# A change to a kernel

A Trainium2 kernel in raw Bass. Each change is traced through the code before it is run; then its result is given, and at the end why.

## The inputs

From the reference program:

~~~python
D_MODEL = 1024
BATCH = 1
SEQ = 512
DEPTH = 2
EXPAND = 2
E_WIDTH = EXPAND * D_MODEL
CONV_W = 3
CHUNK = 128
SG_HEADS = 8
SG_HEAD_DIM = E_WIDTH // SG_HEADS
N_MIXERS = 2
N_A = (DEPTH + 1) // 2
N_B = DEPTH // 2
EPS = 1e-6
kernel_name = "hybrid_shortconv_gmlp_adaln_encoder"
_drawn_inputs = setup_inputs
def setup_inputs(seed: int = 0) -> dict:
    key = jax.random.key(seed)
    ks = jax.random.split(key, 16)
    f32 = jnp.float32
    D, E = D_MODEL, E_WIDTH
    x = jax.random.normal(ks[0], (BATCH, SEQ, D), f32)
    c = jax.random.normal(ks[1], (BATCH, D), f32)
    norm_g = 1.0 + 0.05 * jax.random.normal(ks[2], (DEPTH, D), f32)
    w_mod = 0.2 * D ** -0.5 * jax.random.normal(ks[3], (DEPTH, D, 3 * D), f32)
    b_mod = 0.02 * jax.random.normal(ks[4], (DEPTH, 3 * D), f32)
    a_w_in = D ** -0.5 * jax.random.normal(ks[5], (N_A, D, 4 * E), f32)
    a_w_conv = CONV_W ** -0.5 * jax.random.normal(ks[6], (N_A, E, CONV_W), f32)
    a_w_out = E ** -0.5 * jax.random.normal(ks[7], (N_A, E, D), f32)
    b_w_in = D ** -0.5 * jax.random.normal(ks[8], (N_B, D, 3 * E), f32)
    b_ln_g = 1.0 + 0.05 * jax.random.normal(ks[9], (N_B, E), f32)
    b_ln_b = 0.02 * jax.random.normal(ks[10], (N_B, E), f32)
    b_w_s = CHUNK ** -0.5 * jax.random.normal(ks[11], (N_B, SG_HEADS, CHUNK, CHUNK), f32)
    b_b_s = 1.0 + 0.1 * jax.random.normal(ks[12], (N_B, SG_HEADS, CHUNK), f32)
    b_w_out = E ** -0.5 * jax.random.normal(ks[13], (N_B, E, D), f32)
    final_g = 1.0 + 0.05 * jax.random.normal(ks[14], (D,), f32)
    return {"x": x, "c": c, "norm_g": norm_g, "w_mod": w_mod, "b_mod": b_mod,
            "a_w_in": a_w_in, "a_w_conv": a_w_conv, "a_w_out": a_w_out,
            "b_w_in": b_w_in, "b_ln_g": b_ln_g, "b_ln_b": b_ln_b,
            "b_w_s": b_w_s, "b_b_s": b_b_s, "b_w_out": b_w_out,
            "final_g": final_g}
def setup_inputs(seed=0):
    import zlib
    import numpy as np
    out = dict(_drawn_inputs(seed))
    spreads = {}
    factors = {'norm_g': 5.288, 'b_mod': 3.064, 'b_ln_g': 45.952, 'b_ln_b': 189.746, 'b_b_s': 23.921}
    for name, (base, spread) in spreads.items():
        noise = np.random.default_rng([zlib.crc32(name.encode()), seed]).standard_normal(out[name].shape)
        drawn = base * np.exp(spread * noise) if base else spread * noise
        out[name] = __import__('jax').numpy.asarray(drawn.astype(out[name].dtype))
    for name, factor in factors.items():
        out[name] = (out[name] * factor).astype(out[name].dtype)
    return out
~~~

## The kernel

This version passes the check below. Parts that the changes do not touch are left out, as marked.

~~~python
from contextlib import ExitStack
import numpy as np
import concourse.bass as bass
from concourse import mybir
F32 = mybir.dt.float32
F32R = mybir.dt.float32r
ACT = mybir.ActivationFunctionType
ALU = mybir.AluOpType
P = 128
D = 1024
S = 512
E = 2048
KD = D // P
KE = E // P
NCH = S // P
HALF = S // 2
EPS = 1e-6
SLOT = 1024
RING = 4
N_RSQRT = 6
# ... lines 21 to 30 stand in the diff
OFF = 6
PAIRS = KE // 2
DPAIRS = KD // 2
W_AOUT = 8
W_BV = W_AOUT + 4 * DPAIRS
# ... lines 36 to 48 stand in the diff
PER_STEP = 28
NTH = {}
for _g, _names in enumerate(ORDER):
# ... lines 52 to 68 left out
C_NORM = 0
C_BMOD = C_NORM + 2 * KD
# ... lines 71 to 73 left out
C_FG = C_LNB + KE
C_CONV = C_FG + KD
N_COL = C_CONV + 3 * KE
def build(nc, stream, xt, cols_d, wst_d, bs_d, out):
    ctx = ExitStack()
    with ctx:
        def sb(name, shape, dt=F32):
            return ctx.enter_context(nc.sbuf_tensor(name, shape, dt))
        def sem(name):
            return ctx.enter_context(nc.semaphore(name))
        base = (nc.sbuf_base + 31) // 32 * 32
        sb("arena", [P, 204 * 256])
        def at_kb(name, kb, shape, dt=F32):
            return nc.alloc_sbuf_tensor_at(name, shape, dt, offset=base + 1024 * kb)
        x_s = at_kb("x_s", 0, [P, KD, S])
        w_hi_s = at_kb("w_hi_s", 24, [P, RING, SLOT], F32R)
        w_lo_s = at_kb("w_lo_s", 40, [P, RING, SLOT], F32R)
# ... lines 91 to 96 stand in the diff
        s_hi = at_kb("s_hi", 92, [P, 4, 4, HALF], F32R)
        s_lo = at_kb("s_lo", 108, [P, 4, 4, HALF], F32R)
        s_f = at_kb("s_f", 108, [P, 4, 4, HALF])
        y32 = at_kb("y32", 124, [P, KE, S])
# ... lines 101 to 117 left out
        h_hi = at_kb("h_hi", 60, [P, KD, S], F32R)
        h_lo = at_kb("h_lo", 76, [P, KD, S], F32R)
        raw = at_kb("raw", 156, [P, RING, SLOT])
        tmp = at_kb("tmp", 176, [P, 4, S])
        work = at_kb("work", 184, [P, 2, S])
        ssum = at_kb("ssum", 196, [P, S])
        cols = sb("cols", [P, N_COL])
        silu_c = sb("silu_c", [P, KD])
        mod = sb("mod", [P, 6 * KD])
        amp = sb("amp", [P, 2 * KD])
# ... lines 128 to 134 left out
        ones = sb("ones", [P, P])
# ... lines 136 to 139 left out
        pp = [ctx.enter_context(nc.psum_tensor(f"pp{b}", [P, S], F32)) for b in range(4)]
        p_aux = ctx.enter_context(nc.psum_tensor("p_aux", [P, 4, S], F32))
        p_small, p_rstd = p_aux[:, 0, :], p_aux[:, 1, :]
# ... lines 143 to 146 left out
        landed = [sem(f"landed{j}") for j in range(RING)]
        consumed = sem("consumed")
        hi_cut = sem("hi_cut")
        blocks = sem("blocks")
        cols_in, x_in, ws_in, bs_in = sem("cols_in"), [sem(f"x_in{k}") for k in range(4)], sem("ws_in"), sem("bs_in")
        consts = sem("consts")
        sc_ready = sem("sc_ready")
        acc_used = sem("acc_used")
# ... lines 155 to 167 stand in the diff
        cg_ready, xh_used, sz_ready, bg_used = sem("cg_ready"), sem("xh_used"), sem("sz_ready"), sem("bg_used")
        y_cut = sem("y_cut")
        x_updated = sem("x_updated")
        v_gelu, v_cut = sem("v_gelu"), sem("v_cut")
        u_gelu = sem("u_gelu")
        vn_cut, sv_done, sv_used = sem("vn_cut"), sem("sv_done"), sem("sv_used")
        z_silu = sem("z_silu")
        out_ready, out_sent = sem("out_ready"), sem("out_sent")
        dve_step = sem("dve_step")
        s_sum, s_hi_cut, s_cut = sem("s_sum"), sem("s_hi_cut"), sem("s_cut")
        neg, lo_begun = sem("neg"), sem("lo_begun")
        b11_hi, b11_cut, b2_in = sem("b11_hi"), sem("b11_cut"), [sem(f"b2_in{par}") for par in range(2)]
        t_sum, t_hi_cut, t_cut = sem("t_sum"), sem("t_hi_cut"), sem("t_cut")
        prod, copied, c_sum = sem("prod"), sem("copied"), sem("c_sum")
        conv_in, conv_mid, z_done, y_made, y_hi_cut = (sem(n) for n in ("conv_in", "conv_mid", "z_done", "y_made",
                                                                       "y_hi_cut"))
# ... lines 184 to 191 stand in the diff
            return x_sq[:, k, :]
        def pair_nth(i, g):
# ... lines 194 to 198 left out
        def of_slot(i, g, before):
            return 32 * i + 16 * (g // 2 - 1 + before)
# ... lines 201 to 206 left out
        p_half = [p_rstd, p_pair[0]]
        free_at_start = {"act": [u_gelu, z_silu], "pe": [sv_done, blocks],
                         "dve": [y_cut, x_updated, v_cut]}
# ... lines 210 to 224 stand in the diff
                sp.dma_start(raw[:, j, :], stream[q, :, :]).then_inc(landed[j], 16)
            def pair_used(i, g):
                sp.wait_ge(t_sum, of_pair(i, g, 3, 3))
                sp.wait_ge(b11_cut, of_pair(i, g, 1, 1))
                sp.wait_ge(b2_in[g % 2], of_slot(i, g, 0))
            def load_mod(i, half):
                if i > 1 or half:
                    sp.wait_ge(m_used, 2 * i + half - 2)
# ... lines 233 to 239 stand in the diff
                for g in range(2, 6 if i < PAIRS - 1 else 4):
                    pair_used(i, g - 2)
# ... lines 242 to 302 left out
            sp.wait_ge(out_sent, 16 * KD)
        @block.gpsimd
        def _(pool):
            pool.memset(ident[:, :], 0.0).then_inc(consts, 1)
            pool.memset(ones[:, :], 1.0).then_inc(consts, 1)
            pool.wait_ge(consts, 2)
            pool.affine_select(out=ident[:, :], in_=ident[:, :], compare_op=ALU.not_equal, fill=1.0, base=0,
# ... lines 310 to 337 stand in the diff
                            pool.wait_ge(neg, of_pair(i, g, 1, 1))
                            pool.sem_inc(lo_begun, 1)
                            pool.dma_start(wl[par][:, B_2:B_11].bitcast(F32), raw[:, 2 * par + 1, :],
                                           accum_op=ALU.add).then_inc(b2_in[par], 16)
# ... lines 342 to 346 left out
        def _(act):
            for s in free_at_start["act"]:
                act.sem_inc(s, FREE)
            act.sem_inc(copied, OFF)
            def cut_hi(w, slot, land, first=False, to=w_hi):
                act.wait_ge(landed[slot[1]], land)
                if not first:
# ... lines 354 to 364 stand in the diff
                    act.activation(staged(layer, k, at), staged(layer, k, at), ACT.Identity,
                                   scale=amp[:, KD * layer + k:KD * layer + k + 1],
# ... lines 367 to 372 stand in the diff
                act.wait_ge(x_in[k // 2], 16)
                act.activation(x_squared(k), x_s[:, k, :], ACT.Square).then_inc(sq_ready, 1)
            for kp, before, after in ((0, [0], [2]), (1, [1], []), (2, [3], [5]), (3, [4], [6])):
                if kp == 0:
                    act.wait_ge(consts, 3)
                    act.wait_ge(power_ready, 1)
                    act.wait_ge(sq_added, SQ_START)
                    for st in range(2):
                        ins = act.activation(work[:, 0, P * st:P * (st + 1)], ident[:, :], ACT.Copy,
# ... lines 382 to 389 stand in the diff
                act.wait_ge(amp_ready, kp + 1)
                h_tiles(0, 0, (2 * kp, 2 * kp + 1), ALL)
                for w in after:
                    cut_hi_start(w)
            def whole(i, g):
                par = g % 2
                r = raw[:, 2 * par, :].rearrange("p (k u e) -> p k u e", u=2, e=P)
# ... lines 397 to 403 stand in the diff
                    act.wait_ge(prod, made(i, g - 2, "Q1"))
# ... lines 405 to 411 stand in the diff
            def neg_b2(i, g):
                par = g % 2
                act.activation(wl[par][:, B_2:B_11], raw[:, 2 * par + 1, :], ACT.Copy, scale=-1.0).then_inc(neg, 1)
            def hi_t(i, g, n, first=False):
                act.wait_ge(t_sum, of_pair(i, g, 3, (1, 3)[n]))
                if not first:
                    act.wait_ge(prod, made(i, g - 2, "Q4"))
                at = slice(1024 * n, 1024 * (n + 1))
                act.activation(wh[g % 2][:, at], wt[g % 2][:, at], ACT.Copy).then_inc(t_hi_cut, 1)
            def copy_p(i, g, n, early=False):
                act.wait_ge(prod, made(i, g, ("Q1", "Q6", "Q7")[n]))
                if not early:
# ... lines 424 to 430 stand in the diff
                if u == 0:
                    act.wait_ge(y_made, i)
                act.activation(work[:, u, :], tmp[:, 2 + u, :], ACT.Copy,
                               scale=cols[:, bass.ds(2 * i + (C_CONV + KE + u), 1)]).then_inc(conv_mid, 1)
            def silu_z(i, u):
                act.wait_ge(c_sum, of_pair(i, 2, 3, OFF + 2 + u))
                act.activation(zs[:, u, :], zs[:, u, :], ACT.Silu, scale=(1.0, -1.0)[u]).then_inc(z_done, 1)
            hi_s(0)
            hi_s(1)
            for u in range(2):
# ... lines 441 to 464 stand in the diff
                copy_p(i, g, 0)
                hi_t(i, g + 1, 0)
                copy_p(i, g, 1)
                hi_t(i, g + 1, 1)
# ... lines 469 to 473 left out
            def beside_3(i):
# ... lines 475 to 480 left out
                neg_b2(i, 4)
                copy_p(i, 3, 2)
                silu_z(i, 0)
# ... lines 484 to 497 stand in the diff
                beside_3(i)
                beside_0(i + 1)
# ... lines 500 to 594 left out
        def _(pe):
            for s in free_at_start["pe"]:
                pe.sem_inc(s, FREE)
            def unit(out, stationary, rhs_hi, rhs_lo, kts, first, last, beside=None):
                for n, kt in enumerate(kts):
# ... lines 600 to 604 left out
                    mm = pe.matmul(out, lo, rhs_hi(kt), start=False, stop=last and n == len(kts) - 1)
                return mm
            def weights(ring, u, of=None):
                return lambda n: tuple(a[:, ring, 256 * n + P * u:256 * n + P * (u + 1)]
                                       for a in (of or (w_hi, w_lo)))
            def rows(a, at=ALL):
                return lambda kt: a[:, kt, at]
# ... lines 612 to 624 stand in the diff
                    done = N_LOOP_MODS + layer * len(late_mods(0))
                    pe.wait_ge(m_used, done + ((0, 2, 10), (2, 6, 8))[layer][j])
                    pe.wait_ge(mod_read, ((0, 1, 1), (2, 3, 4))[layer][j])
                at = 2 * (group - (8, 20)[layer]) + t
                mm = pe.matmul(p_small[:, at:at + 1], group_acc(group)[:, P * t:P * (t + 1)], ones[:, 0:1],
# ... lines 630 to 632 left out
            def half_sums(layer, half):
# ... lines 634 to 637 left out
                pe.wait_ge(sq_ready, KD + SQUARES * layer + 6 + 2 * half + 2)
                for st in range(2):
                    mm = pe.matmul(p_half[half][:, st:st + 1], work[:, 1, HALF + P * st:HALF + P * (st + 1)],
                                   ones[:, 0:1], start=False, stop=True, skip_group_check=True)
                mm.then_inc(stat_sum, 1)
            def broadcast(out, n, at):
# ... lines 644 to 701 stand in the diff
                        at = slice(256 * (k % 4) + P * u, 256 * (k % 4) + P * (u + 1))
                        mm = unit(p_pair[u][:, :], lambda _: (w_hi_s[:, w % 4, at], w_lo_s[:, w % 4, at]),
# ... lines 704 to 712 stand in the diff
            pe.wait_ge(sz_ready, 2)
            def product(out, at, width, par, hi_of, lo_of, fresh):
                for k in range(4):
# ... lines 716 to 718 left out
                    mm = pe.matmul(out, lo, hi_of(k), start=False, stop=k == 3, skip_group_check=not fresh)
# ... lines 720 to 900 left out
        def _(dve):
# ... lines 902 to 906 left out
            def step(ins):
                ins.then_inc(dve_step, 1)
                at[0] = at[0] + 1
                return at[0]
# ... lines 911 to 920 left out
            def cut_lo(n, slot, hi=w_hi, lo=w_lo):
                dve.wait_ge(hi_cut, n)
# ... lines 923 to 939 stand in the diff
                else:
                    ins = dve.tensor_scalar(a, w, silu_c[:, kt:kt + 1], None, ALU.mult)
# ... lines 942 to 952 stand in the diff
            def mod_half(src, landed_at, group, half, n, wait_acc=None):
                dve.wait_ge(*landed_at)
                if wait_acc is not None:
                    dve.wait_ge(acc_used, wait_acc)
# ... lines 957 to 996 left out
            def scale_pair(kp, scale, where, layer=1):
                for k in (2 * kp, 2 * kp + 1):
                    dve.tensor_tensor(staged(layer, k, where), (x if layer else x_s)[:, k, where], scale,
                                      ALU.mult).then_inc(h_scaled, 1)
            def cut_h_pair(done, kp, where):
                for k in (2 * kp, 2 * kp + 1):
                    cut_h_tile(done, k, where)
            def cut_h_tile(done, k, where):
# ... lines 1005 to 1082 stand in the diff
                t1, t3, t2, t4 = (wt[par][:, 512 * n:512 * (n + 1)].rearrange("p (k e) -> p k e", e=P) for n in range(4))
                dve.tensor_tensor(wt[par][:, 0:1024].rearrange("p (u k e) -> p u k e", u=2, e=P), b1, b_2,
                                  ALU.add).then_inc(t_sum, 1)
                dve.wait_ge(t_sum, of_pair(i, g, 3, 1))
                dve.tensor_tensor(t2, t1, b2[:, 1, :, :], ALU.add).then_inc(t_sum, 1)
                dve.wait_ge(t_sum, of_pair(i, g, 3, 2))
                dve.tensor_tensor(t4, t2, b2[:, 0, :, :], ALU.add).then_inc(t_sum, 1)
# ... lines 1090 to 1095 left out
            def t_low(i, g, n):
                par, part = g % 2, slice(1024 * n, 1024 * (n + 1))
                dve.wait_ge(t_hi_cut, of_pair(i, g, 2, n + 1))
                dve.tensor_tensor(wl[par][:, part], wt[par][:, part], f32(wh[par][:, part]),
                                  ALU.subtract).then_inc(t_cut, 1)
# ... lines 1101 to 1109 left out
            def c_22(i, g):
                dve.wait_ge(prod, made(i, g, "Q5"))
                dve.wait_ge(copied, of_pair(i, g, 3, OFF + 3))
                c_second(g, halves[1], pc[:, g % 2, 1, :])
# ... lines 1114 to 1123 left out
            def conv_tap(i, u, t, n=None):
                w = cols[:, bass.ds(2 * i + (C_CONV + KE * t + u), 1)]
                if n is not None:
                    after(n)
                to, fro = ((1, S), (0, S - 1)) if t == 0 else ((0, S - 1), (1, S))
                return step(dve.scalar_tensor_tensor(out=work[:, u, to[0]:to[1]], in0=tmp[:, 2 + u, fro[0]:fro[1]],
                                                     scalar=w, in1=work[:, u, to[0]:to[1]],
                                                     op0=ALU.mult, op1=ALU.add))
# ... lines 1132 to 1147 left out
            def cut_y(i, made, base):
                n = []
                for u in range(2):
                    dve.wait_ge(made, base + (u + 1))
                    n.append(step(dve.tensor_scalar(y_hi[:, bass.ds(2 * i + u, 1), :], work[:, u, :], 1.0, None,
                                                    ALU.mult)))
                for u in range(2):
                    after(n[u])
# ... lines 1156 to 1181 stand in the diff
                n[u] = step(dve.tensor_tensor(work[:, u, :], work[:, u, :], tmp[:, u, :], ALU.mult))
            for u in range(2):
                after(n[u])
                dve.wait_ge(blocks, FREE + 14 + u + 1)
# ... lines 1186 to 1200 stand in the diff
                b11_low(i, 2)
                c_12(i, 0)
# ... lines 1203 to 1228 left out
                else:
# ... lines 1230 to 1240 left out
                    make_y(i, at[0])
                    y_low(2)
                    y_low(3)
# ... lines 1244 to 1250 stand in the diff
            def gate(layer, k):
                c = 3 * KD * layer + 2 * KD
                return mod[:, bass.ds(k + c, 1)] if not isinstance(k, int) else mod[:, c + k:c + k + 1]
            def update_x(layer, j):
                for u in range(2):
                    w = (W_AOUT, W_BOUT)[layer]
                    dve.wait_ge(blocks, 8 * j + (FREE + 2 * w + 6 + u + 1))
# ... lines 1258 to 1453 left out
    part = w[row:row + n_tiles * P, col:col + width].reshape(n_tiles, P, width)
# ... lines 1455 to 1460 left out
        for col in (2 * E, 3 * E, 0, E):
# ... lines 1462 to 1467 left out
        for col in (E, 0):
# ... lines 1469 to 1471 left out
    first = iter(np.concatenate([_slot(a_in, 256 * kp, col, 2, 256).reshape(P, 2, 256) for col in (2 * E, 3 * E)],
                                axis=2).reshape(P, SLOT) for kp in range(4))
    w[0:8] = [next(first), next(first), w[4], next(first), next(first), w[5], w[6], w[7]]
    def start_slot(kp, j):
        parts = [_slot(w_mod[0], 256 * j, col + 256 * kp, 2, 256).reshape(P, 2, 256) for col in (D, 0)]
        return np.concatenate(parts, axis=2).reshape(P, SLOT)
    def from_order(order, i, base):
        for n, what in enumerate(order):
# ... lines 1480 to 1512 left out
~~~

## The check

Each version is built for the chip and then run in the instruction-level simulator with its race detector on. The run must end, and the outputs must be finite and agree with the reference within bounds. A version can fail by a data race, a semaphore race, a deadlock, NaN or inf, wrong values, a read of memory that it has not written, or a refusal by the build. The simulator fills memory that was never written with NaN and refuses most reads of bytes that still belong to an earlier tile. The race detector takes semaphore waits and drains, with what follows from them, as order. Queue order serves between TensorE's matmuls and transposes, except in the row-tile case below; on another engine it does not order a compute instruction's write after an earlier compute instruction's read, whatever the distance. It also counts as data races, when nothing orders them, two engines on one PSUM bank and 32-partition quadrant, reads included; two matmuls from different row tiles of one tiling mode into one bank and quadrant; and two Pool instructions in which different Q7 cores both read or both write the same 16 partitions, the cores being counted from each operand's start partition. A wait on an engine's compute instruction covers its earlier compute instructions. Most reads of SBUF or PSUM bytes last written under another tensor's name are refused, padding included.

## Change 1, to the kernel above

~~~diff
--- before.py
+++ after.py
@@ -21,10 +21,9 @@
 X_STEPS = KD + 2 + 1
 SQUARES = KD + 2
 SQ_STEPS = 1 + 6 + 2
-SQ_START = 5
-DIRECT = (3, 5)
+SQ_START = 7
 FREE = 2
-WARM = (15, 3, 12)
+WARM = (6, 2)
 WARM_END = 8
 LEAD = 0
 AHEAD = 3
@@ -36,13 +35,18 @@
 W_BUZ = W_BV + 16
 W_BOUT = W_BUZ + 4 * PAIRS
 W_END = W_BOUT + 4 * DPAIRS
-Q_MINUS_W = 16
+Q_MINUS_W = 0
 START_ORDER = (["s0"] * 4 + [0] + ["s1"] * 4 + [2, 1] + ["s2"] * 4 + [3] + ["s3"] * 4
                + [5, 4, 6, 7, "m0", "m1", "m2", "m3"])
 S_AT = [[q for q, what in enumerate(START_ORDER) if what == f"s{kp}"] for kp in range(4)]
 CUT_ORDER = [what for what in START_ORDER if not isinstance(what, str)]
 Q_START = len(START_ORDER)
 Q_RING = Q_START - 4
+W_ROUNDS = len(CUT_ORDER) // RING
+S_RING = 12
+S_DIRECT = (2, 1, 0, 0)
+WIDE = 120
+WIDE_AT = 32
 A_ORDER = ["m0", "m1", "m2", "m3", 0, 1, 2, 3, 4, 5, 6, 7]
 Q_LATE = Q_START + len(A_ORDER) * (PAIRS - 1)
 ORDER = ("Q1 Q5 Q6 Q2 Q7 Q4", "Q1 Q3 Q6 Q5 Q2 Q7 Q4", "Q1 Q3 Q6 Q5 Q2 Q7 Q4", "Q1 Q3 Q6 Q5 Q7 Q2 Q4 Q3")
@@ -91,6 +95,8 @@
         x_sq = at_kb("x_sq", 124, [P, KD, S])
         hf = at_kb("hf", 140, [P, KD, S])
         acc_s = at_kb("acc_s", 198, [P, 2, S])
+        raw_s = at_kb("raw_s", 92, [P, S_RING, SLOT])
+        silu_w = at_kb("silu_w", 188, [P, KD, WIDE])
         wh = [at_kb(f"wh{par}", 28 * par, [P, N_W], F32R) for par in range(2)]
         wl = [at_kb(f"wl{par}", 28 * par + 14, [P, N_W], F32R) for par in range(2)]
         wt = [at_kb(f"wt{par}", 28 * par + 14, [P, 2048]) for par in range(2)]
@@ -155,13 +161,13 @@
         ws_hi_cut, ws_cut = sem("ws_hi_cut"), sem("ws_cut")
         rs_summed = sem("rs_summed")
         sq_ready = sem("sq_ready")
-        sq_odd = sem("sq_odd")
+        ms_in, s_used, wide_ready = [sem(f"ms_in{j}") for j in range(S_RING)], sem("s_used"), sem("wide_ready")
+        conv_first = sem("conv_first")
         direct_done = sem("direct_done")
         sq_added = sem("sq_added")
         stat_sum, var_ready, power_ready = sem("stat_sum"), sem("var_ready"), sem("power_ready")
         half_done = sem("half_done")
         diag_ready, rstd_bc = sem("diag_ready"), sem("rstd_bc")
-        rstd_copied = sem("rstd_copied")
         amp_ready = sem("amp_ready")
         h_scaled = sem("h_scaled")
         h_made, h_hi_cut, h_cut = sem("h_made"), sem("h_hi_cut"), sem("h_cut")
@@ -184,8 +190,20 @@
         m_in, m_used, mod_read = sem("m_in"), sem("m_used"), sem("mod_read")
         ml_in = [sem(f"ml_in{b}") for b in range(4)]
         x_again = sem("x_again")
-        def q_round(q):
-            return 16 * (q // RING + 1)
+        def w_at(w):
+            n = CUT_ORDER.index(w)
+            return n % RING, 16 * (n // RING + 1)
+        def s_at(kp, j):
+            n = 4 * kp + j
+            return n % S_RING, 16 * (n // S_RING + 1)
+        def small(kp):
+            if kp < 2:
+                return [p_small[:, WIDE_AT + WIDE * t:WIDE_AT + WIDE * t + 1] for t in range(4)]
+            return [p_small[:, 4 * kp + t:4 * kp + t + 1] for t in range(4)]
+        def small_pair(kp, first):
+            if kp < 2:
+                return p_small[:, WIDE_AT:WIDE_AT + 4 * WIDE].rearrange("p (t e) -> p t e", e=WIDE)[:, first:first + 2, 0]
+            return p_small[:, 4 * kp + first:4 * kp + first + 2]
         ALL = slice(0, S)
         halves = [slice(0, HALF), slice(HALF, S)]
         def x_squared(k):
@@ -210,15 +228,25 @@
         block = ctx.enter_context(nc.Block())
         @block.sync
         def _(sp):
-            sp.dma_start(cols[:, :], cols_d[:, :]).then_inc(cols_in, 16)
             for k in range(4):
                 sp.dma_start(x_s[:, 2 * k:2 * k + 2, :], xt[:, 2 * k:2 * k + 2, :]).then_inc(x_in[k], 16)
-            for q in range(RING):
-                sp.dma_start(raw[:, q, :], stream[q, :, :]).then_inc(landed[q], 16)
-            with sp.Fori(1, Q_RING // RING) as r:
-                for j in range(RING):
-                    sp.wait_ge(consumed, RING * r + (j - RING + 1))
-                    sp.dma_start(raw[:, j, :], stream[RING * r + j, :, :]).then_inc(landed[j], 16)
+            for q, what in enumerate(START_ORDER[:Q_RING]):
+                if isinstance(what, str):
+                    kp, j = int(what[1]), START_ORDER[:q].count(what)
+                    slot = s_at(kp, j)[0]
+                    if kp == 2:
+                        sp.wait_ge(sq_added, SQ_START)
+                    if kp == 3:
+                        if j < S_DIRECT[0]:
+                            sp.wait_ge(direct_done, j + 1)
+                        else:
+                            sp.wait_ge(s_used, j + 1 - S_DIRECT[0])
+                    sp.dma_start(raw_s[:, slot, :], stream[q, :, :]).then_inc(ms_in[slot], 16)
+                else:
+                    n = CUT_ORDER.index(what)
+                    if n >= RING:
+                        sp.wait_ge(consumed, n - 3)
+                    sp.dma_start(raw[:, n % RING, :], stream[q, :, :]).then_inc(landed[n % RING], 16)
             def load_slot(i, g, half):
                 q = Q_START + 4 + 12 * (i + g // 4 - 1) + 2 * (g % 4) + half
                 j = 2 * (g % 2) + half
@@ -233,7 +261,7 @@
                 sp.dma_start(raw_m[:, :], stream[mod_q(LOOP_MODS[i], half), :, :]).then_inc(m_in, 16)
             for g in range(2):
                 for half in range(2):
-                    sp.wait_ge(consumed, Q_RING - 3 + 2 * g + half)
+                    sp.wait_ge(consumed, len(CUT_ORDER) - 3 + 2 * g + half)
                     load_slot(1, g, half)
             load_mod(1, 0)
             for i in range(1, PAIRS):
@@ -310,28 +338,10 @@
                                pattern=[[-1, P]], channel_multiplier=1).then_inc(consts, 1)
             pool.memset(minus_half[:, :], -0.5).then_inc(consts, 1)
             pool.wait_ge(consts, 4)
-            for n, k in enumerate((3, 5)):
-                pool.wait_ge(sq_ready, k + 1)
-                if n:
-                    pool.wait_ge(sq_odd, n)
-                pool.tensor_tensor(work[:, 0, :], work[:, 0, :] if n else x_squared(1), x_squared(k),
-                                   ALU.add).then_inc(sq_odd, 1)
             for k in range(N_RSQRT):
                 pool.wait_ge(var_ready, k + 1)
                 pool.tensor_tensor(rstd[:, :], variance[:, :], minus_half[:, :], ALU.pow).then_inc(power_ready, 1)
                 if k == 0:
-                    pool.wait_ge(rstd_copied, 1)
-                    for kp in range(1, DPAIRS + 2):
-                        if kp > 1:
-                            kt = 2 * kp - 3
-                            pool.wait_ge(h_hi_cut, kt + 1)
-                            pool.wait_ge(h_cut, kt)
-                            pool.tensor_tensor(h_lo[:, kt, :], hf[:, kt, :], h_hi[:, kt, :].bitcast(F32),
-                                               ALU.subtract).then_inc(h_cut, 1)
-                        for kt in (2 * kp, 2 * kp + 1):
-                            if kt < KD:
-                                pool.tensor_tensor(hf[:, kt, :], x_s[:, kt, :], work[:, 1, :],
-                                                   ALU.mult).then_inc(h_scaled, 1)
                     with pool.Fori(1, PAIRS) as i:
                         for g in range(4):
                             par = g % 2
@@ -354,11 +364,11 @@
                     act.wait_ge(blocks, 2 * w - (2 * AHEAD - FREE))
                 act.activation(to[:, slot[0], :], raw[:, slot[1], :], ACT.Copy).then_inc(hi_cut, 1)
             def cut_hi_start(w):
-                q = START_ORDER.index(w)
-                cut_hi(w, (w % 4, q % 4), q_round(q), first=w <= AHEAD, to=w_hi_s)
+                slot, land = w_at(w)
+                cut_hi(w, (w % 4, slot), land, first=w <= AHEAD, to=w_hi_s)
             def cut_hi_late(n, s):
                 w = s + AHEAD
-                cut_hi(4 * n + w, (w % 4, w % 4), 16 * (n + 19 + w // 4))
+                cut_hi(4 * n + w, (w % 4, w % 4), 16 * (n + 15 + w // 4))
             def h_tiles(layer, done, tiles, at):
                 for k in tiles:
                     act.wait_ge(h_scaled, done + k + 1)
@@ -367,6 +377,7 @@
                                    bias=mod[:, 3 * KD * layer + k:3 * KD * layer + k + 1]).then_inc(h_made, 1)
                     act.wait_ge(h_made, done + k + 1)
                     act.activation(h_hi[:, k, at], staged(layer, k, at), ACT.Copy).then_inc(h_hi_cut, 1)
+            act.dma_start(cols[:, :], cols_d[:, :]).then_inc(cols_in, 16)
             act.wait_ge(cols_in, 16)
             act.activation(silu_c[:, :], cols[:, C_C:C_C + KD], ACT.Silu).then_inc(sc_ready, 1)
             for k in range(KD):
@@ -382,8 +393,6 @@
                                              scale=rstd[:, st:st + 1])
                     ins.then_inc(diag_ready, 1)
                     cut_hi_start(0)
-                    act.wait_ge(h_scaled, 2)
-                    act.activation(work[:, 1, :], p_rstd[:, :], ACT.Copy).then_inc(rstd_copied, 1)
                 if kp:
                     for w in before:
                         cut_hi_start(w)
@@ -397,7 +406,7 @@
                 return r[:, :, 0, :], wh[par][:, B_11:N_W].rearrange("p (k e) -> p k e", e=P)
             def cut_b11(i, g, first=False):
                 b11, hi = whole(i, g)
-                act.wait_ge(landed[2 * (g % 2)], of_slot(i, g, Q_RING // RING))
+                act.wait_ge(landed[2 * (g % 2)], of_slot(i, g, W_ROUNDS))
                 if first:
                     act.wait_ge(blocks, FREE + (10, 16)[g])
                 else:
@@ -405,7 +414,7 @@
                 act.activation(hi, b11, ACT.Copy).then_inc(b11_hi, 1)
             def hi_b2(i, g, first=False):
                 par = g % 2
-                act.wait_ge(landed[2 * par + 1], of_slot(i, g, Q_RING // RING))
+                act.wait_ge(landed[2 * par + 1], of_slot(i, g, W_ROUNDS))
                 if not first:
                     act.wait_ge(prod, made(i, g - 2, "Q3"))
                 act.activation(wh[par][:, B_2:B_11], raw[:, 2 * par + 1, :], ACT.Copy)
@@ -424,7 +433,7 @@
                     act.wait_ge(c_sum, of_pair(i, g, 3, OFF - 3))
                 act.activation(pc[:, g % 2, (0, 2, 1)[n], :], bank_a[g % 2][:, 0:HALF], ACT.Copy).then_inc(copied, 1)
             def hi_s(n):
-                act.wait_ge(s_sum, n + 1)
+                act.wait_ge(s_sum, (1, 2, 4, 3)[n])
                 act.activation(s_hi[:, n, :, :], s_f[:, n, :, :], ACT.Copy).then_inc(s_hi_cut, 1)
             def conv_centre(i, u):
                 act.wait_ge(conv_in, i)
@@ -441,24 +450,37 @@
                 act.wait_ge(blocks, FREE + 9)
                 act.activation(tmp[:, 2 + u, :], pp[u][:, :], ACT.Copy).then_inc(cg_ready, 1)
             cut_hi_start(7)
-            hi_s(2)
-            hi_s(3)
             cut_b11(1, 0, first=True)
             hi_b2(1, 0, first=True)
             neg_b2(1, 0)
+            hi_t(1, 0, 0, first=True)
+            hi_t(1, 0, 1, first=True)
+            for u in range(2):
+                act.wait_ge(xh_used, u + 1)
+                act.activation(work[:, u, :], tmp[:, 2 + u, :], ACT.Copy,
+                               scale=cols[:, C_CONV + KE + u:C_CONV + KE + u + 1]).then_inc(conv_first, 1)
+            hi_s(2)
             for u in range(2):
                 act.wait_ge(blocks, FREE + 10 + u + 1)
                 act.activation(tmp[:, u, :], p_pair[u][:, :], ACT.Silu).then_inc(sz_ready, 1)
-            hi_t(1, 0, 0, first=True)
-            hi_t(1, 0, 1, first=True)
-            def beside_0(i, first=False):
-                cut_b11(i, 1, first)
+            hi_s(3)
+            def beside_first():
+                cut_b11(1, 1, first=True)
+                copy_p(1, 0, 0)
+                hi_b2(1, 1, first=True)
+                neg_b2(1, 1)
+                copy_p(1, 0, 1)
+                copy_p(1, 0, 2)
+                hi_t(1, 1, 0, first=True)
+                hi_t(1, 1, 1, first=True)
+            def beside_0(i):
+                cut_b11(i, 1)
                 copy_p(i, 0, 0)
-                hi_b2(i, 1, first)
-                hi_t(i, 1, 0, first)
+                hi_b2(i, 1)
+                hi_t(i, 1, 0)
                 copy_p(i, 0, 1)
                 neg_b2(i, 1)
-                hi_t(i, 1, 1, first)
+                hi_t(i, 1, 1)
                 copy_p(i, 0, 2)
             def beside_12(i, g):
                 cut_b11(i, g + 1)
@@ -484,14 +506,14 @@
                 silu_z(i, 1)
                 hi_t(i, 4, 1)
             def cut_hi_first(w):
-                act.wait_ge(landed[w % 4], 16 * (w // 4 + 19))
+                act.wait_ge(landed[w % 4], 16 * (w // 4 + 15))
                 act.wait_ge(prod, made(PAIRS - 1, 2, "Q3"))
                 act.activation(w_hi[:, w % 4, :], raw[:, w % 4, :], ACT.Copy).then_inc(hi_cut, 1)
             def y_high(n, name):
                 act.wait_ge(prod, made(PAIRS - 1, 3, name))
                 act.wait_ge(y_made, n + 1)
                 act.activation(y_hi[:, 2 * n:2 * n + 2, :], y32[:, 2 * n:2 * n + 2, :], ACT.Copy).then_inc(y_hi_cut, 1)
-            beside_0(1, first=True)
+            beside_first()
             with act.Fori(1, PAIRS - 1) as i:
                 beside_12(i, 1)
                 beside_12(i, 2)
@@ -612,13 +634,6 @@
             def keep_clock(n):
                 for _ in range(n):
                     pe.matmul(pp[3][:, 0:P], ones[:, :], ones[:, :], start=True, stop=True)
-            def mod_columns(pairs, used, begun=False, of=consumed):
-                pe.wait_ge(of, used)
-                for col, parts in pairs:
-                    for n, part in enumerate(parts):
-                        mm = pe.matmul(p_small[:, col:col + 1], part, ones[:, 0:1], start=n == 0 and not begun,
-                                       stop=n == len(parts) - 1, skip_group_check=begun)
-                mm.then_inc(acc_used, 1)
             def column(layer, j, n):
                 group, t = COLUMNS[layer][j][n // 2], n % 2
                 if n == 0:
@@ -644,58 +659,59 @@
                 pe.wait_ge(diag_ready, n)
                 pe.matmul(out, ones[:, :], work[:, 0, at], start=True, stop=True).then_inc(rstd_bc, 1)
             def start_columns(kp):
-                mod_columns([(4 * kp + t, [acc_s[:, kp % 2, P * t:P * (t + 1)]]) for t in range(4)], S_AT[kp][3] + 1,
-                            begun=kp == 0)
-            def direct_columns():
-                for n, kt in enumerate(DIRECT):
-                    q = S_AT[0][kt // 2]
-                    pe.wait_ge(landed[q % 4], q_round(q))
+                pe.wait_ge(s_used, 4 * (kp + 1) - sum(S_DIRECT[:kp + 1]))
+                for t in range(4):
+                    mm = pe.matmul(small(kp)[t], acc_s[:, kp % 2, P * t:P * (t + 1)], ones[:, 0:1],
+                                   start=not S_DIRECT[kp], stop=True, skip_group_check=S_DIRECT[kp] > 0)
+                mm.then_inc(acc_used, 1)
+            def direct_columns(kp, j):
+                slot, land = s_at(kp, j)
+                pe.wait_ge(ms_in[slot], land)
+                for n in range(2):
                     for t in range(4):
-                        at = S * (kt % 2) + P * t
-                        mm = pe.matmul(p_small[:, t:t + 1], raw[:, q % 4, at:at + P], silu_c[:, kt:kt + 1],
-                                       start=n == 0 and t == 0, stop=False, skip_group_check=True)
-                    mm.then_inc(direct_done, 1)
+                        mm = pe.matmul(p_small[:, WIDE_AT + WIDE * t:WIDE_AT + WIDE * (t + 1)],
+                                       raw_s[:, slot, S * n + P * t:S * n + P * (t + 1)], silu_w[:, 2 * j + n, :],
+                                       start=j == 0 and n == 0 and t == 0, stop=False, skip_group_check=True)
+                mm.then_inc(direct_done, 1)
             pe.wait_ge(consts, 3)
-            pe.wait_ge(sq_ready, 3)
+            pe.wait_ge(sq_ready, 1)
             keep_clock(WARM[0])
+            pe.wait_ge(wide_ready, 1)
+            direct_columns(0, 0)
             pe.wait_ge(sq_added, SQ_START)
             for st in range(NCH):
                 mm = pe.matmul(p_rstd[:, st:st + 1], ssum[:, P * st:P * (st + 1)], ones[:, 0:1], start=True, stop=True)
             mm.then_inc(stat_sum, 1)
-            pe.wait_ge(sc_ready, 1)
-            direct_columns()
+            direct_columns(0, 1)
+            start_columns(0)
+            broadcast(p_rstd[:, :], 2, ALL)
+            pe.wait_ge(amp_ready, 1)
+            direct_columns(1, 0)
             keep_clock(WARM[1])
-            broadcast(p_rstd[:, :], 2, ALL)
-            start_columns(0)
-            keep_clock(WARM[2])
             for kp in range(4):
                 w = (0, 1, 3, 4)[kp]
-                pe.wait_ge(consumed, START_ORDER.index(w) + 1)
+                pe.wait_ge(consumed, CUT_ORDER.index(w) + 1)
                 def part(b, u, n, stationary, moving, start, stop):
                     at = slice(S * n + P * (2 * b + u), S * n + P * (2 * b + u + 1))
                     return pe.matmul(pp[2 * b + u][:, :], stationary[:, w % 4, at], moving[:, 2 * kp + n, :],
                                      start=start, stop=stop)
                 for n in range(2):
                     k = 2 * kp + n
-                    if k == 0:
-                        pe.wait_ge(h_hi_cut, 1)
-                        for s in (w_hi_s, w_lo_s):
-                            for b in range(2):
-                                for u in range(2):
-                                    part(b, u, n, s, h_hi, s is w_hi_s, False)
+                    pe.wait_ge(h_hi_cut, k + 1)
+                    for s in (w_hi_s, w_lo_s):
+                        for b in range(2):
+                            for u in range(2):
+                                part(b, u, n, s, h_hi, s is w_hi_s and k == 0, False)
                     pe.wait_ge(h_cut, k + 1)
                     for b in range(2):
                         for u in range(2):
-                            if k:
-                                part(b, u, n, w_hi_s, h_hi, False, False)
-                                part(b, u, n, w_lo_s, h_hi, False, False)
                             mm = part(b, u, n, w_hi_s, h_lo, False, k == KD - 1)
                         if n == 1:
                             mm.then_inc(blocks, 1)
-                if kp < 3:
-                    start_columns(kp + 1)
+                if kp == 0:
+                    start_columns(1)
                 w = (2, 5)[kp // 2]
-                pe.wait_ge(consumed, START_ORDER.index(w) + 1)
+                pe.wait_ge(consumed, CUT_ORDER.index(w) + 1)
                 for u in range(2):
                     for n in range(2):
                         k = 2 * kp + n
@@ -704,9 +720,11 @@
                                   rows(h_hi), rows(h_lo), (k,), k == 0, k == KD - 1)
                     if kp % 2:
                         mm.then_inc(blocks, 1)
+                    if u == 0 and kp in (1, 2):
+                        start_columns(kp + 1)
             pe.wait_ge(xh_used, 2)
             for w in (6, 7):
-                pe.wait_ge(consumed, START_ORDER.index(w) + 1)
+                pe.wait_ge(consumed, CUT_ORDER.index(w) + 1)
                 for u in range(2):
                     unit(pp[2 + u][:, :], weights(w % 4, u, (w_hi_s, w_lo_s)), rows(h_hi), rows(h_lo),
                          range(4 * (w - 6), 4 * (w - 5)), w == 6, w == 7).then_inc(blocks, 1)
@@ -923,17 +941,17 @@
                 dve.tensor_tensor(lo[:, slot[0], :], raw[:, slot[1], :], f32(hi[:, slot[0], :]),
                                   ALU.subtract).then_inc(consumed, 1)
             def cut_lo_start(w):
-                cut_lo(CUT_ORDER.index(w) + 1, (w % 4, START_ORDER.index(w) % 4), w_hi_s, w_lo_s)
+                cut_lo(CUT_ORDER.index(w) + 1, (w % 4, w_at(w)[0]), w_hi_s, w_lo_s)
             def cut_lo_late(n, s):
                 w = s + AHEAD
                 cut_lo(4 * n + (w + 1), (w % 4, w % 4))
             start_at = [None, 0]
             def start_tile(kp, kt):
-                q, n = S_AT[kp][kt // 2], kt % 2
-                a, w = acc_s[:, kp % 2, :], raw[:, q % 4, S * n:S * (n + 1)]
+                (slot, land), n = s_at(kp, kt // 2), kt % 2
+                a, w = acc_s[:, kp % 2, :], raw_s[:, slot, S * n:S * (n + 1)]
                 if n == 0:
-                    dve.wait_ge(landed[q % 4], q_round(q))
-                if kt:
+                    dve.wait_ge(ms_in[slot], land)
+                if kt > 2 * S_DIRECT[kp]:
                     dve.wait_ge(*start_at)
                     ins = dve.scalar_tensor_tensor(out=a, in0=w, scalar=silu_c[:, kt:kt + 1], in1=a,
                                                    op0=ALU.mult, op1=ALU.add)
@@ -942,11 +960,8 @@
                 if n == 0:
                     start_at[:] = dve_step, step(ins)
                 else:
-                    ins.then_inc(consumed, 1)
-                    start_at[:] = consumed, q + 1
-            def release(n):
-                dve.wait_ge(direct_done, n + 1)
-                dve.sem_inc(consumed, 1)
+                    ins.then_inc(s_used, 1)
+                    start_at[:] = s_used, 4 * kp + kt // 2 + 1 - sum(S_DIRECT[:kp + 1])
             def start_tiles(kp, *kts):
                 for kt in kts:
                     start_tile(kp, kt)
@@ -1005,78 +1020,90 @@
                 dve.wait_ge(h_hi_cut, done + k + 1)
                 dve.tensor_tensor(h_lo[:, k, where], staged(done, k, where), f32(h_hi[:, k, where]),
                                   ALU.subtract).then_inc(h_cut, 1)
-            for n, k in enumerate((2, 4, 6, 7)):
+            dve.wait_ge(sc_ready, 1)
+            dve.tensor_copy(silu_w[:, :, :], silu_c[:, :].unsqueeze(2).broadcast_to([P, KD, WIDE])).then_inc(wide_ready, 1)
+            for k in range(1, KD):
                 dve.wait_ge(sq_ready, k + 1)
-                if n:
-                    dve.wait_ge(sq_added, n)
-                dve.tensor_tensor(ssum[:, :], ssum[:, :] if n else x_squared(0), x_squared(k),
+                if k > 1:
+                    dve.wait_ge(sq_added, k - 1)
+                dve.tensor_tensor(ssum[:, :], ssum[:, :] if k > 1 else x_squared(0), x_squared(k),
                                   ALU.add).then_inc(sq_added, 1)
-            dve.wait_ge(sc_ready, 1)
-            start_tiles(0, 0)
-            dve.wait_ge(sq_odd, 2)
-            dve.wait_ge(sq_added, 4)
-            dve.tensor_tensor(ssum[:, :], ssum[:, :], work[:, 0, :], ALU.add).then_inc(sq_added, 1)
-            start_tiles(0, 1)
+            start_tiles(0, 4, 5)
             dve.wait_ge(stat_sum, 1)
             rsqrt(1, p_rstd[:, 0:NCH], 1.0 / D, NCH)
-            start_tiles(0, 2, 4)
+            start_tiles(0, 6, 7)
             dve.wait_ge(power_ready, 1)
             for st in range(2, 4):
                 ins = dve.tensor_scalar(work[:, 0, P * st:P * (st + 1)], ident[:, :], rstd[:, st:st + 1], None,
                                         ALU.mult)
             ins.then_inc(diag_ready, 1)
-            start_tiles(0, 6)
-            for n in range(len(DIRECT)):
-                release(n)
-            start_tiles(0, 7)
-            dve.wait_ge(rstd_bc, 1)
-            scale_pair(0, p_rstd[:, :], ALL, 0)
-            for kp in range(4):
-                if kp == 2:
-                    cut_lo_start(3)
+            def start_amp(kp):
                 dve.wait_ge(acc_used, kp + 1)
+                if kp == 0:
+                    dve.wait_ge(cols_in, 16)
                 k = 2 * kp
-                n = step(dve.scalar_tensor_tensor(out=amp[:, k:k + 2], in0=p_small[:, 4 * kp:4 * kp + 2], scalar=1.0,
-                                                  in1=cols[:, C_BMOD + KD + k:C_BMOD + KD + k + 2],
-                                                  op0=ALU.add, op1=ALU.add))
-                m = step(dve.tensor_tensor(mod[:, k:k + 2], p_small[:, 4 * kp + 2:4 * kp + 4],
+                step(dve.scalar_tensor_tensor(out=amp[:, k:k + 2], in0=small_pair(kp, 0), scalar=1.0,
+                                              in1=cols[:, C_BMOD + KD + k:C_BMOD + KD + k + 2],
+                                              op0=ALU.add, op1=ALU.add))
+                m = step(dve.tensor_tensor(mod[:, k:k + 2], small_pair(kp, 2),
                                            cols[:, C_BMOD + k:C_BMOD + k + 2], ALU.add))
                 after(m)
                 dve.tensor_tensor(amp[:, k:k + 2], amp[:, k:k + 2], cols[:, C_NORM + k:C_NORM + k + 2],
                                   ALU.mult).then_inc(amp_ready, 1)
-                if kp != 2:
-                    cut_lo_start((0, 1, 3, 4)[kp])
-                if kp < 3:
-                    start_tiles(kp + 1, *((0, 1) if kp in (0, 2) else (0,)))
-                cut_h_tile(0, 2 * kp, ALL)
-                if kp < 3:
-                    start_tiles(kp + 1, *((2, 3) if kp in (0, 2) else (1, 2, 3)))
-                if kp < 3:
-                    start_tiles(kp + 1, 4, 5, 6, 7)
-                if kp % 2 == 0:
-                    cut_lo_start((2, 5)[kp // 2])
+            start_amp(0)
+            dve.wait_ge(rstd_bc, 1)
+            scale_pair(0, p_rstd[:, :], ALL, 0)
+            cut_lo_start(0)
+            start_tiles(1, 2, 3)
+            cut_h_tile(0, 0, ALL)
+            start_tiles(1, 4)
+            cut_h_tile(0, 1, ALL)
+            start_tiles(1, 5, 6, 7)
+            cut_lo_start(2)
+            start_amp(1)
+            scale_pair(1, p_rstd[:, :], ALL, 0)
+            cut_lo_start(1)
+            cut_h_tile(0, 2, ALL)
+            start_tiles(2, 0)
+            cut_h_tile(0, 3, ALL)
+            start_tiles(2, 1, 2, 3, 4, 5, 6, 7)
+            scale_pair(2, p_rstd[:, :], ALL, 0)
+            start_amp(2)
+            cut_lo_start(3)
+            start_tiles(3, 0)
+            cut_h_tile(0, 4, ALL)
+            start_tiles(3, 1)
+            cut_h_tile(0, 5, ALL)
+            start_tiles(3, 2)
+            cut_lo_start(5)
+            start_tiles(3, 3, 4, 5, 6, 7)
+            scale_pair(3, p_rstd[:, :], ALL, 0)
+            start_amp(3)
+            cut_lo_start(4)
+            cut_h_tile(0, 6, ALL)
+            cut_h_tile(0, 7, ALL)
             def h_part(t, kh):
                 return hf[:, 4 * kh:4 * kh + 4, halves[t]]
-            def s_sums():
-                dve.wait_ge(h_hi_cut, KD)
-                dve.tensor_tensor(s_f[:, 0, :, :], h_part(1, 1), h_part(1, 0), ALU.subtract).then_inc(s_sum, 1)
-                dve.wait_ge(s_sum, 1)
-                dve.scalar_tensor_tensor(out=s_f[:, 1, :, :], in0=s_f[:, 0, :, :], scalar=-1.0, in1=h_part(0, 0),
-                                         op0=ALU.mult, op1=ALU.subtract).then_inc(s_sum, 1)
-                dve.tensor_tensor(s_f[:, 2, :, :], h_part(0, 0), h_part(1, 0), ALU.subtract).then_inc(s_sum, 1)
-                dve.wait_ge(s_sum, 2)
-                dve.scalar_tensor_tensor(out=s_f[:, 3, :, :], in0=s_f[:, 1, :, :], scalar=-1.0, in1=h_part(0, 1),
-                                         op0=ALU.mult, op1=ALU.subtract).then_inc(s_sum, 1)
+            def s_sum_at(n):
+                out = s_f[:, n, :, :]
+                if n == 0:
+                    dve.wait_ge(h_hi_cut, KD)
+                    ins = dve.tensor_tensor(out, h_part(1, 1), h_part(1, 0), ALU.subtract)
+                elif n == 2:
+                    ins = dve.tensor_tensor(out, h_part(0, 0), h_part(1, 0), ALU.subtract)
+                else:
+                    dve.wait_ge(s_sum, (n + 1) // 2)
+                    ins = dve.scalar_tensor_tensor(out=out, in0=s_f[:, n // 2, :, :], scalar=-1.0,
+                                                   in1=h_part(0, n // 2), op0=ALU.mult, op1=ALU.subtract)
+                ins.then_inc(s_sum, 1)
             def s_low(n):
                 dve.wait_ge(s_hi_cut, n + 1)
                 dve.tensor_tensor(s_lo[:, n, :, :], s_f[:, n, :, :], f32(s_hi[:, n, :, :]),
                                   ALU.subtract).then_inc(s_cut, 1)
-            def t_sums(i, g, first=False):
+            def t_sums(i, g):
                 par = g % 2
                 for half in range(2):
-                    dve.wait_ge(landed[2 * par + half], of_slot(i, g, Q_RING // RING))
-                if first and g == 1:
-                    dve.wait_ge(blocks, FREE + 16)
+                    dve.wait_ge(landed[2 * par + half], of_slot(i, g, W_ROUNDS))
                 b1 = raw[:, 2 * par, :].rearrange("p (k u e) -> p u k e", u=2, e=P)
                 b_2 = raw[:, 2 * par:2 * par + 2, :].rearrange("p s (k u e) -> p s u k e", u=2, e=P)[:, :, 1, :, :]
                 b2 = raw[:, 2 * par + 1, :].rearrange("p (k u e) -> p u k e", u=2, e=P)
@@ -1156,26 +1183,28 @@
                     dve.tensor_tensor(y_lo[:, bass.ds(2 * i + u, 1), :], work[:, u, :],
                                       f32(y_hi[:, bass.ds(2 * i + u, 1), :]), ALU.subtract).then_inc(y_cut, 1)
             cut_lo_start(6)
-            s_sums()
+            s_sum_at(0)
+            s_sum_at(1)
+            s_sum_at(3)
             for u in range(2):
                 dve.wait_ge(cg_ready, u + 1)
                 dve.wait_ge(blocks, FREE + 10)
                 dve.tensor_tensor(tmp[:, 2 + u, :], tmp[:, 2 + u, :], pp[2 + u][:, :],
                                   ALU.mult).then_inc(xh_used, 1)
+            cut_lo_start(7)
             s_low(0)
-            s_low(1)
-            cut_lo_start(7)
             t_sums(1, 0)
             b11_low(1, 0)
+            t_low(1, 0, 0)
+            s_low(1)
+            t_low(1, 0, 1)
+            s_sum_at(2)
             n = []
             for u in range(2):
-                dve.wait_ge(xh_used, u + 1)
-                w = cols[:, C_CONV + KE + u:C_CONV + KE + u + 1]
-                n.append(step(dve.tensor_scalar(work[:, u, :], tmp[:, 2 + u, :], w, None, ALU.mult)))
-            n = [conv_tap(0, u, 2, conv_tap(0, u, 0, n[u])) for u in range(2)]
-            t_low(1, 0, 0)
-            t_low(1, 0, 1)
-            s_low(2)
+                dve.wait_ge(conv_first, u + 1)
+                n.append(conv_tap(0, u, 2, conv_tap(0, u, 0)))
+                if u == 0:
+                    s_low(2)
             for u in range(2):
                 after(n[u])
                 dve.wait_ge(sz_ready, u + 1)
@@ -1186,15 +1215,18 @@
                 ins = dve.tensor_tensor(y32[:, u, :], work[:, u, :], pp[2 + u][:, :], ALU.mult)
                 ins.then_inc((bg_used, y_made)[u], 1)
             s_low(3)
-            def beside_0(i, first=False):
-                t_sums(i, 1, first)
+            def beside_0(i):
+                t_sums(i, 1)
                 b11_low(i, 1)
-                if not first:
+                if isinstance(i, int) and i == 1:
+                    c_22(i, 0)
+                else:
                     c_12(i, -1)
                     make_y(i - 1, at[0])
                 t_low(i, 1, 0)
                 t_low(i, 1, 1)
-                c_22(i, 0)
+                if not isinstance(i, int) or i > 1:
+                    c_22(i, 0)
             def beside(i):
                 c_first(i, 0)
                 t_sums(i, 2)
@@ -1244,7 +1276,7 @@
                     cut_lo_first(W_AOUT + 2)
             def cut_lo_first(w):
                 cut_lo(w + 1, (w % 4, w % 4))
-            beside_0(1, first=True)
+            beside_0(1)
             loop(1, 6, 3 + 3 + 2 + 2 + 1, beside)
             beside(6)
             beside(7)
~~~

### Trace

1. Hunks in order:
- Constants: SQ_START 7, Q_MINUS_W 0, W_ROUNDS, S_RING 12, S_DIRECT (2,1,0,0), WIDE 120.
- New `raw_s` at 92 KB and `silu_w` at 188 KB.
- Semaphores `ms_in[12]`, `s_used`, `wide_ready`, `conv_first` in; `sq_odd`, `rstd_copied` out.
- Helpers `w_at`, `s_at`, `small`, `small_pair`.
- SP: unrolled start loads on two rings. Pool: square sums, scaling and h_lo removed.
- ACT: `cols` DMA, landed counts, reordered hi_s/hi_t/copy_p, first conv centre.
- PE: wide direct columns and a new start order. DVE: the whole start reordered, `s_sum_at`, and `c_22(1, 0)` earlier.

2. Space. `raw_s` is 12 × 4 KiB, 92..140, and ends where `hf` begins. `silu_w` is 8·120·4 = 3840 bytes, 188..191.75, after `work` (184..188) and before `ssum` (196). Slots 8..11 lie on `x_sq` (124..140). SP waits `sq_added, SQ_START` (7) before the s2 loads. The seventh DVE add follows sq_ready 8, so all squares are written and read. Tensors in the omitted allocation lines cannot be compared.

3. Start ring. CUT_ORDER is [0,2,1,3,5,4,6,7] and Q_RING is 24, so all 8 w slots and 16 s slots load. w_at gives 0→(0,16), 2→(1,16), 1→(2,16), 3→(3,16), 5→(0,32), 4→(1,32), 6→(2,32), 7→(3,32). Is the cut order the same on both engines? ACT cuts 0,2,1,3,5,4,6,7. DVE calls cut_lo_start with 0,2,1,3,5,4,6,7. hi_cut and consumed counts match. SP's reload waits `consumed, n - 3`: n=4 needs 1, n=7 needs 4. load_slot waits 5..8, each the last cut of its slot.

4. Later counts. Start rounds per landed slot fall from 6 to 2. cut_b11(1,0) waits 32 + 16(−1+2) = 48, the third load. cut_hi_first(8) waits 16·(2+15), round 17 = 2 + 14 + 1. consumed loses 16 increments, matched by Q_MINUS_W 16→0. acc_used still receives 4 at the start. Omitted users of these counts cannot be checked.

5. s ring. s3 reuses slots 0..3 with target 32. Slots 0,1 wait direct_done 1,2; slots 2,3 wait s_used 1,2. PE is the only reader of kp 0's slots 0,1, and DVE tiles 4..7 read slots 2,3. s_used per kp is 2,3,4,4, totals 2,5,9,13; start_columns waits 4−2, 8−3, 12−3, 16−3, the same. start_at for kp1 kt3 is 4+1+1−3 = 3, correct. First tiles are kt 4, 2, 0, 0 and take the multiply arm, since `kt > 2 * S_DIRECT[kp]` is false there.

6. acc_s reuse: start_tile(2,0) writes half 0 after start_amp(0)'s acc_used 1; start_tile(3,0) writes half 1 after acc_used 2. Both close.

7. p_small. Direct matmuls write columns 32..511 (32 + 4·120 = 512, within the bank). The first has start=True and clears the bank's bits; t=1..3 then find clear bits and overwrite, and later ones add. start_columns(0) with start=False adds on columns 32+120t, whose bits are set, as the Trainium skill's PSUM page describes. direct_columns(1,0) clears again after `amp_ready, 1`, so kp 0's values were read. Could start_columns(2)'s start=True destroy kp 1? Bits clear but data stays, and kp 1's accumulation is finished. Can PE write the bank during start_amp(1)? start_columns(2) needs s_used 9, which DVE gives only after start_amp(1); start_columns(3) needs 13, after start_amp(2). start_columns(1) follows amp_ready 1. No bank conflict.

8. Values. A slot tile holds 256 scale then 256 shift columns; t=0,1 feed amp and t=2,3 feed mod. `silu_w[:, 2*j+n, :]` matches kt. Every wide column holds the same product and column 0 is read. silu_w is written after sc_ready and read after wide_ready. start_amp waits cols_in itself, which covers the move of `cols` to the ACT queue.

9. Scaling now on DVE. x_s landed is covered by sq_ready 8. p_rstd is written after diag_ready 2 (past rsqrt's reads) and read after rstd_bc. h_scaled, h_hi_cut and h_cut now each come from one engine, in order. PE waits `h_hi_cut, k+1` and `h_cut, k+1`.

10. Deadlock by hand. kp0: PE stat_sum needs only the adds. DVE start_tiles(0,6,7) gives s_used 2, start_columns(0) gives acc_used 1, and start_amp(0) frees both PE and ACT. start_amp(1) needs acc_used 2: PE kp0 needs consumed 1 and h_cut 2, both earlier on DVE; s_used 5 also. start_amp(2) needs PE kp1: w 2 and w 1 cut, h_cut 4, s_used 9, all earlier. start_amp(3) needs w 3, w 5, h_cut 6, s_used 13, all earlier; ACT's cut of 5 needs blocks 6, given by kp1's first parts (the inc is per b, so two per kp). SP's load of 5 needs only consumed 1, behind s3 loads that wait for early reads. No cycle.

11. s sums. Order is 0,1,3,2; hi_s waits (1,2,4,3). s_low(0) overwrites s_f[0], which sum 1 read: sum 3 already waited s_sum 2. s_low(1) overwrites s_f[1], which sum 3 read, while ACT's hi_s(1) waited only 2. Is that read ordered? t_sums(1,0) stands between and waits t_sum 1, an increment of a later DVE instruction, so it covers sum 3. It closes. Writing s_f over raw_s slots 4..7 is ordered by acc_used 2, which follows PE's direct read and s_used 5.

12. First conv. ACT writes `work[:, u, :]` after xh_used u+1; DVE taps wait conv_first u+1, which also covers DVE's own tmp write. ACT hi_t's precede it and need t_sums, which DVE issues before. hi_s(2) needs s_sum 4, issued after t_low(1,0,1), whose hi_t is earlier on ACT. No cycle.

13. t_sums lost its `blocks, FREE + 16`. wt[1] at 42..50 lies on w_lo_s (40..56), read by PE for w 6. The y32 product just before waits `blocks, FREE + 14 + u + 1`, 16 for u=1, on the same DVE. The write is ordered.

14. c_22(1,0) now precedes t_low(1,1). It waits Q5 and three copies; ACT's beside_first issues all three before hi_t(1,1,·). g=0's Q7 needs no t_cut of g=1 as far as printed; the product waits are omitted. neg_b2 precedes copy_p 1, so Pool also advances. For a register i the old order remains.

15. Weighing: counts, ring reuse, bank sharing and order all close. The riskiest new access is s_low(1) over s_f[1], closed by `dve.wait_ge(t_sum, of_pair(i, g, 3, 1))`; next is wt[1], closed by the blocks wait of step 13. The remaining doubt is in omitted allocations and product waits. The forecast is a pass.

Verdict before the run: it passes the check (chance of passing: 82 in 100).

### Result

The version passed the check. It also gave the right result on a Trainium2 chip.

## Why change 1 passed

A near version read memory that it had not written, or went out of bounds:

~~~text
RuntimeError: Attempt to read data for sbuf tensor s_f_65 (id: 23) accessed memory that's potentially conflicting with
  - s_lo_64 (line 91, 
~~~

From that version to this one:

~~~diff
--- before.py
+++ after.py
@@ -434,5 +434,5 @@
                 act.activation(pc[:, g % 2, (0, 2, 1)[n], :], bank_a[g % 2][:, 0:HALF], ACT.Copy).then_inc(copied, 1)
             def hi_s(n):
-                act.wait_ge(s_sum, n + 1)
+                act.wait_ge(s_sum, (1, 2, 4, 3)[n])
                 act.activation(s_hi[:, n, :, :], s_f[:, n, :, :], ACT.Copy).then_inc(s_hi_cut, 1)
             def conv_centre(i, u):
@@ -1093,5 +1093,5 @@
                     ins = dve.tensor_tensor(out, h_part(0, 0), h_part(1, 0), ALU.subtract)
                 else:
-                    dve.wait_ge(s_sum, n)
+                    dve.wait_ge(s_sum, (n + 1) // 2)
                     ins = dve.scalar_tensor_tensor(out=out, in0=s_f[:, n // 2, :, :], scalar=-1.0,
                                                    in1=h_part(0, n // 2), op0=ALU.mult, op1=ALU.subtract)
@@ -1186,4 +1186,5 @@
             s_sum_at(0)
             s_sum_at(1)
+            s_sum_at(3)
             for u in range(2):
                 dve.wait_ge(cg_ready, u + 1)
@@ -1199,5 +1200,4 @@
             t_low(1, 0, 1)
             s_sum_at(2)
-            s_sum_at(3)
             n = []
             for u in range(2):
~~~

`s_lo` and `s_f` are both placed at 108 KB, so `s_low(n)` replaces sum n with its low part in the same bytes. Sum 3 reads sum 1: `s_sum_at(3)` takes `in0=s_f[:, n // 2, :, :]`, and 3 // 2 is 1. It must therefore be issued before `s_low(1)`.

The passing version calls `s_sum_at(0)`, `s_sum_at(1)`, `s_sum_at(3)` and only later `s_low(0)` and `s_low(1)`. The later sum 2 reads only `hf`. The `t_sum` waits inside `t_sums(1, 0)` cover sum 3's read before `s_low(1)` writes.

The counts follow the new order 0, 1, 3, 2. Sum 3 waits (3 + 1) // 2 = 2, and `hi_s` waits `(1, 2, 4, 3)[n]`.

The near version called `s_sum_at(3)` after `s_low(1)`. Its message refuses a read of `s_f` that conflicts with `s_lo`. The message names the tensors but not the slice; index 1 is the likely one. The rule that most reads of bytes last written under another tensor's name are refused comes from the check and the message. Beyond the name, sum 3 would have used a low part in place of the sum. What the near version does on a chip was not run.

The trace in hindsight. The forecast was right. Step 11 decided it: it puts sum 3 ahead of `s_low(1)` and closes the overwrite with the `t_sum` wait. It treats the matter as an ordering question and does not mention the rule about names, but the same call order satisfies both.

Two details are false. Step 10 says "PE stat_sum needs only the adds"; PE also waits `wide_ready` and, in `direct_columns(0, 0)`, the `ms_in` of slot 0. Neither makes a cycle. Step 13 says "16 for u=1"; the wait is FREE + 16 = 18, equal to the removed one, so its conclusion stands.

Steps 2, 4, 14 and 15 left omitted allocations, count users and product waits open. The simulator pass settles them for the check, and the chip run gave the right result.

To carry over. When sums that feed one another are reordered and their low parts are written over them in place, list which sum each later one reads, keep that read before the overwrite, and recount the shared semaphore in the new order.
